# A change to a kernel

A Trainium2 kernel in raw Bass. Each change is traced through the code before it is run; then its result is given, and at the end why.

## The inputs

From the reference program:

~~~python
D_MODEL = 2048
BATCH = 1
SEQ = 256
DEPTH = 1
HEAD_DIM = 64
D_MIX = D_MODEL
N_MIX_HEADS = D_MIX // HEAD_DIM
N_CONV_GROUPS = N_MIX_HEADS // 4
N_FOX_HEADS = (N_MIX_HEADS - N_CONV_GROUPS) // 2
N_NSA_HEADS = N_MIX_HEADS - N_CONV_GROUPS - N_FOX_HEADS
NSA_GROUP = 4
N_NSA_KV = N_NSA_HEADS // NSA_GROUP
D_FOX = N_FOX_HEADS * HEAD_DIM
D_NSA = N_NSA_HEADS * HEAD_DIM
D_NSA_KV = N_NSA_KV * HEAD_DIM
D_CONV = N_CONV_GROUPS * HEAD_DIM
IN_SPLITS = (D_FOX, D_FOX, D_FOX, N_FOX_HEADS,
             D_NSA, D_NSA_KV, D_NSA_KV, D_NSA_KV, D_NSA_KV, D_NSA_KV, D_NSA_KV, 3 * N_NSA_HEADS,
             D_CONV, D_CONV)
D_IN = sum(IN_SPLITS)
D_FF = 4 * D_MODEL
Q_BLOCK = 128
CMP_LEN = 32
CMP_STRIDE = 16
SEL_LEN = 64
N_SEL = 16
WINDOW = 512
CONV_WIDTH = 31
N_BUCKETS = 32
MAX_DISTANCE = 128
EPS = 1e-6
NEG = -1e30
BIG = 1e9
kernel_name = "hybrid_fox_nsa_conformer_adaln_trunk"
_drawn_inputs = setup_inputs
def setup_inputs(seed: int = 0) -> dict:
    key = jax.random.key(seed)
    ks = jax.random.split(key, 24)
    n = jax.random.normal
    f32 = jnp.float32
    L, Dh = CMP_LEN, HEAD_DIM
    return {
        "x": n(ks[0], (BATCH, SEQ, D_MODEL), f32),
        "c": n(ks[1], (BATCH, D_MODEL), f32),
        "w_mod": n(ks[2], (DEPTH, D_MODEL, 6 * D_MODEL), f32) * (0.5 * D_MODEL ** -0.5),
        "b_mod": n(ks[3], (DEPTH, 6 * D_MODEL), f32) * 0.02,
        "norm1_g": 1.0 + 0.05 * n(ks[4], (DEPTH, D_MODEL), f32),
        "w_in": n(ks[5], (DEPTH, D_MODEL, D_IN), f32) * D_MODEL ** -0.5,
        "b_f": jax.random.uniform(ks[6], (DEPTH, N_FOX_HEADS), f32, 3.0, 6.0),
        "w_cmp_k": n(ks[7], (DEPTH, L, Dh, Dh), f32) * (L * Dh) ** -0.5,
        "w_cmp_v": n(ks[8], (DEPTH, L, Dh, Dh), f32) * (L * Dh) ** -0.5,
        "pos_cmp": n(ks[9], (DEPTH, L, Dh), f32) * 0.5,
        "conv_w": n(ks[10], (DEPTH, CONV_WIDTH, D_CONV), f32) * CONV_WIDTH ** -0.5,
        "conv_b": n(ks[11], (DEPTH, D_CONV), f32) * 0.02,
        "conv_ln_g": 1.0 + 0.05 * n(ks[12], (DEPTH, D_CONV), f32),
        "conv_ln_b": n(ks[13], (DEPTH, D_CONV), f32) * 0.02,
        "w_out": n(ks[14], (DEPTH, D_MIX, D_MODEL), f32) * D_MIX ** -0.5,
        "norm2_g": 1.0 + 0.05 * n(ks[15], (DEPTH, D_MODEL), f32),
        "w_mlp1": n(ks[16], (DEPTH, D_MODEL, D_FF), f32) * D_MODEL ** -0.5,
        "w_mlp2": n(ks[17], (DEPTH, D_FF, D_MODEL), f32) * D_FF ** -0.5,
        "rel_bias": n(ks[18], (N_BUCKETS, N_NSA_HEADS), f32) * 0.5,
        "final_g": 1.0 + 0.05 * n(ks[19], (D_MODEL,), f32),
    }
def setup_inputs(seed=0):
    import zlib
    import numpy as np
    out = dict(_drawn_inputs(seed))
    spreads = {}
    factors = {'norm1_g': 6.885,
     'b_f': 4.004,
     'conv_b': 29.718,
     'conv_ln_g': 24.863,
     'conv_ln_b': 62.929,
     'rel_bias': 2.702,
     'norm2_g': 4.973,
     'pos_cmp': 3.029}
    for name, (base, spread) in spreads.items():
        noise = np.random.default_rng([zlib.crc32(name.encode()), seed]).standard_normal(out[name].shape)
        drawn = base * np.exp(spread * noise) if base else spread * noise
        out[name] = __import__('jax').numpy.asarray(drawn.astype(out[name].dtype))
    for name, factor in factors.items():
        out[name] = (out[name] * factor).astype(out[name].dtype)
    return out
~~~

## The kernel

This version passes the check below. Parts that the changes do not touch are left out, as marked.

~~~python
import math
from contextlib import ExitStack
import numpy as np
import concourse.bass as bass
from concourse import mybir
P = 128
D = 2048
S = 256
TT = S // P
KT = D // P
FF = 4 * D
HD = 64
NFOX = 12
NNSA = 12
# ... lines 15 to 22 left out
GW = 512
# ... lines 24 to 28 left out
QUARTERS = 4
HALVES = 8
# ... lines 31 to 60 left out
G_OUT = N_IN
G_MLP = G_OUT + 4
# ... lines 63 to 71 left out
FOX_STEPS = NFOX + 1
# ... lines 73 to 79 left out
OUT_PAIR = (1, 0, 2, 3)
EARLY_PAIR = (None, None, 1, 0)
OUT_END = [last_half(i, range(8)) for i in range(4)]
EARLY_END = [last_half(i, range(3)) for i in range(4)]
LAST_OUT = IN_HALVES + OUT_HALVES - 1
BY_TILE = 4
RAW_B = (1, 2, 3)
PRE_ITEMS = 4
# ... lines 88 to 98 left out
NSA_TURN = NSA_SLOT + AHEAD
# ... lines 100 to 118 left out
def pairs(step):
    first, count, t = (0, NFOX, step) if step < FOX_STEPS else (NFOX, 2 * NNSA, step - FOX_STEPS)
# ... lines 121 to 145 left out
FIRST_UP += [(i, j) for j in range(4, 8) for i in range(4)]
UP_PAIR = (0, 1, 2, 3)
END_ORDER = (4, 5, 6, 7, 0, 1, 2, 3)
# ... lines 149 to 154 stand in the diff
def view(ap, dims, shift=0):
    return bass.AP(ap.tensor, ap.offset + shift, [list(ap.ap[0])] + [list(d) for d in dims])
def build(nc, x_d, c_d, wmod_d, bcol_d, bmod_d, n1_d, n2_d, fg_d, main_d, tail_d, bf_d, wck_d, wcv_d, pos_d,
          convw_d, convb_d, lng_d, lnb_d, rel_d, onehot_d, out_d):
# ... lines 159 to 164 stand in the diff
            return where.enter_context(nc.sbuf_tensor(name, shape, dt))
        def sem(name):
            return ctx.enter_context(nc.semaphore(name))
        raw = [sb(f"raw{i}", [P, 4 * GW]) for i in range(4)]
        w_hi = [sb(f"w_hi{i}", [P, 2 * GW], f32r) for i in range(4)]
# ... lines 170 to 175 stand in the diff
        tri = sb("tri", [P, P])
        causal = sb("causal", [P, S])
        neg_id = sb("neg_id", [P, NFOX])
# ... lines 179 to 216 left out
        def at(name, start, shape, dt=f32):
            return nc.alloc_sbuf_tensor_at(name, shape, dt, offset=arena_at + start)
        def in_hold(name, start, shape, dt=f32):
            return nc.alloc_sbuf_tensor_at(name, shape, dt, offset=hold_at + start)
        K = 1024
# ... lines 222 to 254 left out
        f_split = at("f_split", AT_XN + 20 * K, [P, 3 * P], f32r)
        fox_hi = at("fox_hi", 0, [P, 6, S], f32r)
        fox_lo = at("fox_lo", 6 * K, [P, 6, S], f32r)
# ... lines 258 to 263 stand in the diff
        xn2 = at("xn2", 48 * K, [P, TT, D])
        late = at("late", 48 * K, [P, 2, D])
        late_raw = [at(f"late_raw{i}", start, [P, D]) for i, start in enumerate((0, 8 * K, 32 * K, 40 * K))]
        h2_f = [at(f"h2_f{i}", 64 * K + 2 * K * i, [P, 2 * S]) for i in range(2)]
        upd = at("upd", 64 * K, [P, TT * GW])
        relu = at("relu", 64 * K, [P, 4 * S])
        u_hi = at("u_hi", 0, [P, KT, S], f32r)
# ... lines 271 to 276 stand in the diff
        rstd_b = in_hold("rstd_b", 30 * K, [P, S])
        p_cmp_t = z_t[:, 21:24, :]
        var_b, root_b, inv_b, newton_b = (conv_in[:, i, 0:S] for i in range(4))
        quad = [ctx.enter_context(nc.psum_tensor(f"quad{i}", [P, 4 * GW], f32)) for i in range(2)]
        pair = [quad[i // 2][:, i % 2 * 2 * GW:(i % 2 + 1) * 2 * GW] for i in range(4)]
# ... lines 282 to 293 left out
        raw_full = [sem(f"raw_full{i}") for i in range(4)]
        mod_full = [sem(f"mod_full{i}") for i in range(2)]
        late_full = [sem(f"late_full{i}") for i in range(4)]
        hi_done = sem("hi_done")
        lo_done = sem("lo_done")
        pe_half = sem("pe_half")
        evac_act = sem("evac_act")
        evac_dve = sem("evac_dve")
# ... lines 302 to 314 left out
        raw_ps = sem("raw_ps")
# ... lines 316 to 322 left out
        xn_ok = sem("xn_ok")
        xn_act = sem("xn_act")
        late_ok = sem("late_ok")
        last_sum = sem("last_sum")
# ... lines 327 to 336 left out
        u_ready = sem("u_ready")
        dve_c = sem("dve_c")
# ... lines 339 to 383 left out
        up_used = sem("up_used")
        up_square = sem("up_square")
# ... lines 386 to 390 left out
        x2_sum = sem("x2_sum")
        fg_in = sem("fg_in")
        y_gain = sem("y_gain")
# ... lines 394 to 400 stand in the diff
            by_feature = bank[:, :].rearrange("p (k t) -> p k t", k=4)
            if g == CA:
                return [(conv_in[:, :, CONV_W - 1:], by_feature)]
            if g == CG:
                return [(conv_y[:, :, :], by_feature)]
            by_token = bank[:, :].rearrange("p (t n) -> p t n", t=TT)
# ... lines 407 to 435 left out
        def _(sp):
            def weights(g, q):
                sp.wait_ge(lo_done, (g - 1) * 8 + 2 * q + 2)
                sp.dma_start(raw[q][:, :], main_d[g * 4 + q, :, :]).then_inc(raw_full[q], 16)
            def modulation(m, slot):
                sp.wait_ge(mod_step, m)
                sp.dma_start(mod_raw[slot][:, :], wmod_d[m, :, :]).then_inc(mod_full[slot], 16)
            def late_modulation(j):
                if j >= LATE_SLOTS:
                    sp.wait_ge(mod_step, MOD_LATE + j - LATE_SLOTS + 2)
                dst, full, _ = late_buffer(j)
# ... lines 447 to 455 left out
            def early_modulation(m, steps):
                sp.wait_ge(mod_step, steps)
                dst, full, _ = mod_buffer(m)
# ... lines 459 to 473 left out
            def small_loads():
# ... lines 475 to 479 left out
                for dst, src in loads:
                    sp.dma_start(dst, src).then_inc(small_in, 16)
            def next_quarter(r):
                sp.wait_ge(lo_done, 2 * (r - 4) + 2)
                g, q = IN_QUARTERS[r] if r < N_IN_Q else (None, None)
                if g == TL:
                    sp.dma_start(raw[r % 4][:, 0:4 * TAIL], tail_d[q, :, :]).then_inc(raw_full[r % 4], 16)
                else:
                    sp.dma_start(raw[r % 4][:, :], main_d[r, :, :]).then_inc(raw_full[r % 4], 16)
# ... lines 489 to 491 left out
            for turn, (half, _) in enumerate(TURNS):
# ... lines 493 to 502 left out
                if turn == X2_TURN:
                    sp.wait_ge(mt_ps, 6)
                    for tt in range(TT):
                        sp.dma_start(x2[:, tt, 0:2 * GW], x_d[tt * P:(tt + 1) * P, 0:2 * GW]).then_inc(x2_in, 16)
                    late_modulation(3)
                if turn == NSA_TURN + 12:
                    sp.wait_ge(pe_half, max(EARLY_END[2:] + [last_half(i, range(3)) for i in range(2)]))
                    late_modulation(2)
            sp.wait_ge(x2_sum, 3)
            sp.wait_ge(pe_half, IN_HALVES + OUT_HALVES - 3)
            late_modulation(4)
            late_modulation(5)
            m = MOD_LATE + LATE_SLOTS
            def mlp_loads(q):
# ... lines 517 to 523 stand in the diff
                    weights(G_MLP + n // 8 + 1, n // 2 % 4)
                for _ in range(LATE_LOADS.get(n, 0)):
                    late_modulation(m - MOD_LATE)
                    m += 1
# ... lines 528 to 537 stand in the diff
                        sp.wait_ge(done, 2 * tt + n + 1)
                        cols = slice(*parts[n])
                        sp.dma_start(out_d[tt * P:(tt + 1) * P, cols], y_out[tt][:, cols]).then_inc(y_out_s, 16)
            sp.wait_ge(y_out_s, 8 * 16)
        @block.gpsimd
        def _(pool):
# ... lines 544 to 567 left out
            nc.gpsimd.memset(bias_p[:, :], NEG).then_inc(consts, 1)
            def compressed_zeros():
                pool.wait_ge(pe_half, IN_HALVES)
                pool.wait_ge(mt_ps, 3)
# ... lines 572 to 577 stand in the diff
                    for i in (2, 3):
                        pool.wait_ge(early_scaled, i - 1)
                        pool.dma_start(early[i - 2][:, :].rearrange("p (t n) -> p t n", t=TT),
                                       x_d[:, i * GW:(i + 1) * GW].rearrange("(t p) n -> p t n", p=P),
                                       accum_op=ALU.add).then_inc(early_x, 16)
                a = acc[1 - s]
                pool.wait_ge(mod_step, (1, MOD_G2 + 1)[s])
# ... lines 585 to 590 stand in the diff
            act.wait_ge(c_in, 16)
            A(c_tmp[:, :], c_col[:, :], ACT.Sigmoid).then_inc(c_sig, 1)
            def sqrt_table(n):
# ... lines 594 to 604 left out
            for n in range(2):
                act.wait_ge(c_ps, n + 1)
                cols = slice(n * (D // 2), (n + 1) * (D // 2))
                A(acc[0][:, cols], quad[0][:, cols], ACT.Copy).then_inc(c_row, 1)
# ... lines 609 to 611 left out
            def scale_x(half):
                act.wait_ge(rstd_ok, 1)
                cols = slice(half * (D // 2), (half + 1) * (D // 2))
                for tt in range(TT):
                    A(x_a[:, tt, cols], x_a[:, tt, cols], ACT.Copy, scale=rstd[:, tt:tt + 1]).then_inc(xn_ok, 1)
            def copy_x(b):
                act.wait_ge(xt_ps, b + 1)
                A(xn_t[:, 2 * b:2 * b + 2, :], aux[b % 2][:, :].rearrange("p (k t) -> p k t", k=2),
                  ACT.Copy).then_inc(xt_ok, 1)
            def weight_hi(g, j, width=GW, end=False):
                act.wait_ge(raw_full[j // 2], (g + 1) * 16)
                dst = end_hi[j - 4] if end else w_hi[j % 4]
# ... lines 624 to 629 stand in the diff
                act.wait_ge(col_ok, b + 1)
                act.wait_ge(xt_ok, b + 1)
                if b >= 2:
# ... lines 633 to 637 left out
                A(act_hi[:, 2 * b:2 * b + 2, :], h_f[b % 2][:, :].rearrange("p (k t) -> p k t", k=2), ACT.Copy)\
                    .then_inc(h_hi, 1)
            def bias_rows():
                act.wait_ge(consts, 1)
                act.wait_ge(bias_ps, 1)
                A(bias_p[:, P - 1:P - 1 + S], aux[3][0:NNSA, 0:S], ACT.Copy, scale=SCALE).then_inc(bias_row, 1)
                act.wait_ge(bias_row, 1)
                act.dma_start(bias_scratch[:, :], bias_p[:, :]).then_inc(bias_out, 16)
            def copy_result(u):
                act.wait_ge(pe_half, UNIT_END[u])
# ... lines 648 to 717 left out
            for turn, (half, step) in enumerate(TURNS):
# ... lines 719 to 735 left out
                if step is not None:
                    scored, transposed, _ = pairs(step)
# ... lines 738 to 768 left out
                if turn in (NSA_TURN - PRE_ITEMS + 1, NSA_TURN - PRE_ITEMS + 2):
                    part = turn - NSA_TURN + PRE_ITEMS - 1
# ... lines 771 to 822 left out
            def normalized(b):
# ... lines 824 to 826 left out
                else:
                    act.wait_ge(xt_ps, KT // 2 + b - KT // 4 + 1)
                    A(late_tile(b), aux[b % 2][:, :], ACT.Copy).then_inc(late_ok, 1)
            def first_relu(i):
                if i:
                    act.wait_ge(u_ready, i)
                A(relu[:, :], pair[UP_PAIR[i]][:, :], ACT.Relu).then_inc(up_used, 1)
            def copy_rest(q, i):
                act.wait_ge(u_ready, q * 4 + i)
                banks = quad[i % 2][:, :].rearrange("p (m h t) -> p m h t", m=4, h=2)
                A(relu[:, :].rearrange("p (k t) -> p k t", k=4), banks[:, :, 1, :], ACT.Copy).then_inc(up_copy, 1)
            def cast_up(q, i):
                act.wait_ge(up_square, q * 4 + (i - 3))
# ... lines 840 to 842 left out
            for n in range(4, 8 * HALVES):
# ... lines 844 to 849 left out
                for i in range(4):
                    if n == relu_half(i):
                        act.wait_ge(pe_half, G_MLP * 8 + 28 + i + 1)
                        first_relu(i)
                weight_hi(G_MLP + n // 8, n % 8)
            def mlp_quarter(q, final=False):
                for i in range(8):
                    g = q * 8 + (G_MLP + i)
                    for j in range(HALVES):
                        if j == 4 and 1 <= i <= 4:
                            act.wait_ge(pe_half, g * 8)
# ... lines 861 to 866 stand in the diff
                        if final and (i, j) == (5, 2):
                            act.wait_ge(pe_mod, 5)
                            for cg in range(4):
                                A(acc[0][:, cg * GW:(cg + 1) * GW], aux[cg][:, :], ACT.Copy)\
# ... lines 871 to 876 stand in the diff
                            squares(2, 2, SUMS - 1, mod_raw)
            with act.Fori(1, QUARTERS - 1) as q:
                mlp_quarter(q)
            mlp_quarter(QUARTERS - 1, final=True)
# ... lines 881 to 895 left out
        def _(pe):
            mm = nc.tensor.matmul
            def feature_rows(par, j, k, kk, begin, end):
                for m in range(4):
                    out = pair[par][:, m * S:(m + 1) * S]
                    cols = slice(kk * GW + m * P, kk * GW + (m + 1) * P)
                    hi, lo = w_hi[j % 4][:, cols], w_lo[j % 4][:, cols]
# ... lines 903 to 906 left out
            def merged_rows(par, j, k, kk, begin, end):
                for m in range(4):
                    out = quad[par][:, m * GW:(m + 1) * GW]
                    cols = slice(kk * GW + m * P, kk * GW + (m + 1) * P)
                    mm(out, w_hi[j % 4][:, cols], act_both[:, k, :, :].rearrange("p h t -> p (h t)"),
                       start=begin, stop=False, skip_group_check=True)
                    last = mm(out[:, 0:S], w_lo[j % 4][:, cols], act_hi[:, k, :], start=False, stop=end,
                              skip_group_check=True)
                return last
            def token_rows(par, j, k, kk, a_hi, a_lo, begin, end, width=GW, tiles=range(TT), weights=None):
                for tt in tiles:
                    out = pair[par][:, tt * GW:tt * GW + width]
                    cols = slice(kk * width, (kk + 1) * width)
# ... lines 920 to 928 stand in the diff
                    pe.wait_ge(lo_done, g * 8 + (j + 1))
                    for kk in range(2):
                        k = 2 * j + kk
                        last = merged_rows(par, j, k, kk, k == 0, k == KT - 1)
                    last.then_inc(pe_half, 1)
            def down_group(q, cg, gates=False):
                g = q * 8 + (G_MLP + 4 + cg)
                for j in range(HALVES):
                    if gates and j == 6:
                        pe.wait_ge(up_used, 4 * QUARTERS)
                        pe.wait_ge(mod_step, 6 * KT + 1)
                        rows(0, [aux[n][:, :] for n in range(4)])
                    pe.wait_ge(u_ready, q * 4 + (j // 2 + 1))
                    pe.wait_ge(lo_done, g * 8 + (j + 1))
# ... lines 943 to 948 stand in the diff
                for tt in range(TT):
                    for n, j in enumerate(END_ORDER):
                        if tt == 0:
                            pe.wait_ge(u_ready, (QUARTERS - 1) * 4 + (j // 2 + 1))
                            pe.wait_ge(lo_done, g * 8 + (n + 1))
                        weights = (w_hi[j], w_lo[j]) if j < 4 else (end_hi[j - 4], end_lo[j - 4])
# ... lines 955 to 959 left out
            def half_in(n):
                u, j = HALF_AT[n]
                g, q0, nq, at, opened, closed = UNITS[u]
                if j == 0 and opened and BEFORE[u] is not None:
                    if BEFORE[u] in COPIED:
                        pe.wait_ge(evac_act, COPIED.index(BEFORE[u]) + 1)
                    else:
                        pe.wait_ge(evac_add, ADDED.index(BEFORE[u]) + 1)
                pe.wait_ge(h_ready, 2 * q0 + j + 1)
                pe.wait_ge(lo_done, n + 1)
                for kk in range(2):
                    k = 4 * q0 + 2 * j + kk
                    begin = opened and j == kk == 0
                    end = closed and j == 2 * nq - 1 and kk == 1
# ... lines 974 to 977 left out
                last.then_inc(pe_half, 1)
# ... lines 979 to 989 left out
            def x_transposes(b):
                pe.wait_ge(xn_ok, TT if b < KT // 4 else 2 * TT)
# ... lines 992 to 1003 left out
            def half_out(n, tiles=range(TT)):
# ... lines 1005 to 1020 left out
                hi, lo = (fox_hi, fox_lo) if j < 3 else (nsa_hi, nsa_lo) if j < 6 else (conv_hi, conv_lo)
                for kk in range(2):
                    begin = kk == 0 and (j == 0 or i >= 2 and j == 6)
                    end = kk == 1 and n + 1 in (OUT_END[i], EARLY_END[i] if i >= 2 else None)
# ... lines 1025 to 1267 left out
            def first_half():
                pe.wait_ge(first_hi, 2 * TT)
                pe.wait_ge(lo_done, G_MLP * 8 + 1)
                for k in range(2):
                    for m in range(4):
                        out = pair[UP_PAIR[0]][:, m * S:(m + 1) * S]
                        cols = slice(k * GW + m * P, k * GW + (m + 1) * P)
                        mm(out, w_hi[0][:, cols], act_hi[:, k, :], start=k == 0 and m % 2 == 0, stop=False,
                           skip_group_check=True)
                        mm(out, w_lo[0][:, cols], act_hi[:, k, :], start=False, stop=False, skip_group_check=True)
                pe.wait_ge(h2_ready, 1)
                for k in range(2):
                    for m in range(4):
                        out = pair[UP_PAIR[0]][:, m * S:(m + 1) * S]
                        cols = slice(k * GW + m * P, k * GW + (m + 1) * P)
                        last = mm(out, w_hi[0][:, cols], act_lo[:, k, :], start=False, stop=False,
                                  skip_group_check=True)
                last.then_inc(pe_half, 1)
            def first_up():
# ... lines 1287 to 1290 left out
                pe.wait_ge(evac_dve, 4)
                first_half()
                for n, (i, j) in enumerate(FIRST_UP):
# ... lines 1294 to 1304 left out
                    pe.wait_ge(lo_done, G_MLP * 8 + n + 1)
                    for kk in range(2):
                        k = 2 * j + kk
                        last = feature_rows(UP_PAIR[i], n, k, kk, k == 0, k == KT - 1)
                    last.then_inc(pe_half, 1)
# ... lines 1310 to 1316 stand in the diff
            for cg in range(4):
                pe.wait_ge(up_used, cg + 1)
                down_group(0, cg)
# ... lines 1320 to 1327 stand in the diff
                if cg == 2:
                    pe.wait_ge(gate_row, 8)
                down_group(QUARTERS - 1, cg, cg == 0)
            last_down_group()
        @block.vector
        def _(dve):
# ... lines 1334 to 1336 left out
            def link(ins):
                ins.then_inc(dve_c, 1)
                chain[0] += 1
                dve.wait_ge(dve_c, chain[0])
            def weight_lo(g, j, width=GW, last=None):
                dve.wait_ge(hi_done, g * 8 + ((j if last is None else last) + 1))
                end = last is not None and j >= 4
                hi, lo = (end_hi[j - 4], end_lo[j - 4]) if end else (w_hi[j % 4], w_lo[j % 4])
                TTn(lo[:, 0:2 * width], block_half(raw, j, width), hi[:, 0:2 * width].bitcast(f32), ALU.subtract)\
                    .then_inc(lo_done, 1)
# ... lines 1347 to 1352 left out
            def modulation_row(m, k, gate, src, full, arrivals, first=False):
# ... lines 1354 to 1358 left out
                STT(out, src[:, :], c_act[:, bass.ds(k, 1)], out, ALU.mult, ALU.add).then_inc(mod_step, 1)
# ... lines 1360 to 1365 left out
            def scale_shift(first, count, done, gain, at):
# ... lines 1367 to 1369 left out
                STT(scale_h[:, at:at + count], view(m_sum[:, cols], [[2, count]], 1), 1.0, gain[:, at:at + count],
                    ALU.add, ALU.mult).then_inc(col_ok, 1)
# ... lines 1372 to 1458 left out
            def outputs(unit):
# ... lines 1460 to 1463 left out
                bank = view(o_bank, [[4 * HD, TT], [HD, 4], [1, HD]])
# ... lines 1465 to 1498 left out
            def mix_lo(n):
                dve.wait_ge(mt_hi, n + 1)
                hi, lo, k = (fox_hi, fox_lo, 2 * n) if n < 3 else (nsa_hi, nsa_lo, 2 * n - 6)
# ... lines 1502 to 1517 left out
            def last_residual(tt):
                cols = slice(3 * GW, 4 * GW)
                bank = bank3[OUT_PAIR[3]]
# ... lines 1521 to 1577 left out
            for turn, (half, step) in enumerate(TURNS):
# ... lines 1579 to 1585 left out
                if step is not None:
                    scored, _, summed = pairs(step)
# ... lines 1588 to 1621 left out
                if turn == F_SLOT + AHEAD:
# ... lines 1623 to 1627 left out
                    for base in (0, HD):
                        sums, rest = spare[base:base + NFOX, 0:3 * P], base + HD // 2
# ... lines 1630 to 1733 left out
            TS(xn2[:, 0, NORM_LATE], x2[:, 0, NORM_LATE], rstd[:, 0:1], None, ALU.mult).then_inc(xn_ok, 1)
            def first_square(i):
                tiles = slice(4 * i, 4 * i + 4)
                r3 = relu[:, :].rearrange("p (k t) -> p k t", k=4)
                dve.wait_ge(up_used, i + 1)
                TTn(relu[:, :], relu[:, :], relu[:, :], ALU.mult).then_inc(u_step, 1)
                dve.wait_ge(u_step, 2 * i + 1)
                v.tensor_copy(u_hi[:, tiles, :], r3).then_inc(u_step, 1)
                dve.wait_ge(u_step, 2 * i + 2)
                TTn(u_lo[:, tiles, :], r3, u_hi[:, tiles, :].bitcast(f32), ALU.subtract).then_inc(u_ready, 1)
            def up_sum(q, i):
# ... lines 1745 to 1747 left out
                TTn(r3, r3, banks[:, :, 0, :], ALU.add).then_inc(up_used, 1)
                dve.wait_ge(up_used, q * 4 + (i + 1))
                STT(relu[:, :], relu[:, :], 0.0, relu[:, :], ALU.max, ALU.mult).then_inc(up_square, 1)
            def up_rest(q, i):
                tiles = slice(4 * i, 4 * i + 4)
                dve.wait_ge(u_cast, q * 4 + (i - 3))
                TTn(u_lo[:, tiles, :], relu[:, :].rearrange("p (k t) -> p k t", k=4),
                    u_hi[:, tiles, :].bitcast(f32), ALU.subtract).then_inc(u_ready, 1)
            def down_sum(q, cg, first=False):
                cols = slice(cg * GW, (cg + 1) * GW)
                dve.wait_ge(pe_half, q * 64 + 8 * (G_MLP + 4 + cg + 1))
                if first:
                    v.tensor_copy(y[:, :, cols], bank3[cg]).then_inc(evac_dve, 1)
# ... lines 1761 to 1767 stand in the diff
                    cols = slice(cg * GW, (cg + 1) * GW)
                    link(TTn(y[:, :, cols], y[:, :, cols], view(acc[0][:, cols], [[0, TT], [1, GW]]), ALU.mult))
                    TTn(x2[:, :, cols], x2[:, :, cols], y[:, :, cols], ALU.add).then_inc(x2_sum, 1)
                    yield
# ... lines 1772 to 1777 stand in the diff
                TTn(x2[:, :, cols], x2[:, :, cols], upd3, ALU.add).then_inc(x2_sum, 1)
                dve.wait_ge(x2_sum, 8 + cg + 1)
                TTn(y[:, :, cols], x2[:, :, cols], view(acc[1][:, cols], [[0, TT], [1, GW]]), ALU.mult)\
# ... lines 1781 to 1802 stand in the diff
                            gate2_row(q, i)
            def gate2_row(q, i, first=False):
                modulation_row(q * 4 + (5 * KT + i), q * 4 + i, 1, mod_raw[i % 2], mod_full[i % 2],
                               q * 32 + 16 * (MOD_USES[MOD_LATE - 2] + 3 + i // 2 + 1), first)
# ... lines 1807 to 1809 left out
            for n in range(4, 8 * HALVES):
# ... lines 1811 to 1817 left out
                if n % 8 == 4 and n // 8 >= 5:
                    down_sum(0, n // 8 - 5, first=True)
                weight_lo(G_MLP + n // 8, n % 8)
                if n in LATE_MODS:
                    j = LATE_AHEAD + LATE_MODS.index(n)
                    modulation_column(MOD_LATE + j, *late_buffer(j))
                if n in LATE_SCALE:
                    at, count, done = LATE_SCALE[n]
# ... lines 1826 to 1835 stand in the diff
                dve.wait_ge(x2_sum, SUMS - 1)
                for n in range(2):
                    cols, bank = end_half(n), slice(n * (GW // 2), (n + 1) * (GW // 2))
                    link(TTn(upd3[:, tt, bank], bank3[3][:, tt, bank], acc[0][:, cols], ALU.mult))
                    TTn(x2[:, tt, cols], x2[:, tt, cols], upd3[:, tt, bank], ALU.add).then_inc(end_sum, 1)
                cols = slice(3 * GW, 4 * GW)
                dve.wait_ge(end_sum, 2 * tt + 2)
                TTn(y[:, tt, cols], x2[:, tt, cols], acc[1][:, cols], ALU.mult).then_inc(y_gain, 1)
            def last_rms(tt):
# ... lines 1845 to 1848 left out
                STT(mean_sq[:, at], ssq_end[:, tt, 1:2], 1.0 / D, part_ms[:, at], ALU.mult, ALU.add).then_inc(dve_ms, 1)
# ... lines 1850 to 1867 left out
def blocks(w):
    n = w.shape[1] // GW
    return w.reshape(4, 4, P, n, GW).transpose(3, 0, 2, 1, 4).reshape(n * 4, P, 4 * GW)
def by_partition(a, tiles):
    return np.ascontiguousarray(np.asarray(a).reshape(tiles, P).T)
def kernel(x, c, w_mod, b_mod, norm1_g, w_in, b_f, w_cmp_k, w_cmp_v, pos_cmp, conv_w, conv_b, conv_ln_g,
# ... lines 1874 to 1888 left out
    at = dict(zip(names, np.split(w_in, np.cumsum(sizes)[:-1], axis=1)))
# ... lines 1890 to 1895 left out
    w1, w2 = np.asarray(w_mlp1)[0], np.asarray(w_mlp2)[0]
    w_o = blocks(np.asarray(w_out)[0]).reshape(16, P, 2, 2 * GW).transpose(0, 2, 1, 3).reshape(32, P, 2 * GW)
    w_o = w_o[[8 * i + j for i, j in OUT_ITEMS]].reshape(16, 2, P, 2 * GW).transpose(0, 2, 1, 3).reshape(16, P, 4 * GW)
    w_i = np.stack([quarters[g][q] for g, q in IN_QUARTERS])
    w_i[:4] = w_i[:4].reshape(4, P, 2, 2 * GW).transpose(2, 0, 1, 3).reshape(4, 2, P, 2 * GW).transpose(0, 2, 1, 3)\
        .reshape(4, P, 4 * GW)
    stream = [w_i, w_o]
    first_up = blocks(w1[:, :D]).reshape(16, P, 2, 2 * GW).transpose(0, 2, 1, 3).reshape(32, P, 2 * GW)
# ... lines 1904 to 1910 stand in the diff
        "c": by_partition(c, KT),
        "w_mod": np.concatenate([w_h1, mod[:, g1].reshape(KT, P, D), w_h2, mod[:, g2].reshape(KT, P, D)]),
        "b_mod_cols": np.concatenate([b_h1, b_h2], axis=1),
# ... lines 1914 to 1916 left out
        "final_g": np.asarray(final_g).reshape(1, D),
        "w_main": np.concatenate(stream),
# ... lines 1919 to 1943 left out
~~~

## The check

Each version is built for the chip and then run in the instruction-level simulator with its race detector on. The run must end, and the outputs must be finite and agree with the reference within bounds. A version can fail by a data race, a semaphore race, a deadlock, NaN or inf, wrong values, a read of memory that it has not written, or a refusal by the build. The simulator fills memory that was never written with NaN and refuses most reads of bytes that still belong to an earlier tile.

## Change 1, to the kernel above

~~~diff
--- before.py
+++ after.py
@@ -149,6 +149,12 @@
 LATE_SCALE = {6: (8, 2, MOD_LATE + 4), 12: (10, 2, MOD_LATE + 8), 18: (12, 2, MOD_LATE + 12), 24: (14, 2, MOD_G2)}
 LATE_H = {13: 4, 17: 5, 21: 6, 26: 7}
 G2_ROW_AT = (42, 47, 53, 59)
+HW = GW // 2
+SPLIT_HALVES = (1, 3, 5)
+N_SPLIT = len(SPLIT_HALVES)
+SPLIT_QUARTERS = range(1, QUARTERS - 1)
+def split_of(cg, j):
+    return cg * N_SPLIT + SPLIT_HALVES.index(j)
 def relu_half(i):
     return 32 + 2 * i
 H_AT = {12: 2, 20: 3, 27: 4, 33: 5, 39: 6, 45: 7}
@@ -159,6 +165,7 @@
     f32, f32r = mybir.dt.float32, mybir.dt.float32r
     ALU, ACT, AX = mybir.AluOpType, mybir.ActivationFunctionType, mybir.AxisListType
     bias_scratch = nc.dram_tensor("bias_scratch", (NNSA, BPAD), f32, kind="Internal").ap()
+    x2_scratch = nc.dram_tensor("x2_scratch", (P, TT * D), f32, kind="Internal").ap()
     ctx = ExitStack()
     with ctx:
         def sb(name, shape, dt=f32, where=ctx):
@@ -170,6 +177,7 @@
         w_lo = [sb(f"w_lo{i}", [P, 2 * GW], f32r) for i in range(4)]
         mod_raw = [sb(f"mod_raw{i}", [P, D]) for i in range(2)]
         acc = [sb(f"acc{i}", [P, D]) for i in range(2)]
+        acc_at, mod_at = nc.sbuf_base - 4 * D, nc.sbuf_base - 16 * D
         ident = sb("ident", [P, P])
         ones = sb("ones", [P, P])
         ones_conv = sb("ones_conv", [P, P])
@@ -258,6 +266,7 @@
         conv_hi = at("conv_hi", 38 * K, [P, CT, S], f32r)
         conv_lo = in_hold("conv_lo", 28 * K, [P, CT, S], f32r)
         early = [at("early2", 32 * K, [P, TT * GW]), sb("early3", [P, TT * GW])]
+        early_at = nc.sbuf_base - 4 * TT * GW
         p_cmp = at("p_cmp", AT_XN, [P, TT, NNSA, 32])
         s_cmp = at("s_cmp", AT_XN + 3 * K, [P, TT, NNSA, 16])
         x2 = at("x2", 16 * K, [P, TT, D])
@@ -271,6 +280,15 @@
         u_lo = at("u_lo", 32 * K, [P, KT, S], f32r)
         y = at("y", 48 * K, [P, TT, D])
         y_out = [raw[i] for i in range(2)]
+        def split_parts(name, starts, width):
+            sums = [nc.alloc_sbuf_tensor_at(f"{name}_sum{i}", [P, width], f32, offset=start + 4 * width)
+                    for i, start in enumerate(starts)]
+            hi, lo = ([nc.alloc_sbuf_tensor_at(f"{name}_{part}{i}", [P, width], f32r, offset=start + 4 * width * n)
+                       for i, start in enumerate(starts)] for n, part in enumerate(("hi", "lo")))
+            return sums, hi, lo
+        shared = at("shared", 16 * K, [P, 4, 2 * GW])
+        t_sum, t_hi, t_lo = split_parts("t", [mod_at + 4 * D * i for i in range(2)], 2 * GW)
+        s_sum, s_hi, s_lo = split_parts("s", [early_at, acc_at, acc_at + 8 * GW], GW)
         end_hi = [in_hold(f"end_hi{i}", 4 * K * i, [P, 2 * GW], f32r) for i in range(4)]
         end_lo = [in_hold(f"end_lo{i}", 16 * K + 4 * K * i, [P, 2 * GW], f32r) for i in range(4)]
         x_r = {b: in_hold(f"x_r{b}", (22 + 2 * b) * K, [P, 2 * S]) for b in RAW_B}
@@ -394,7 +412,20 @@
         y_ok = sem("y_ok")
         y_ok_act = sem("y_ok_act")
         y_out_s = sem("y_out_s")
+        x2_saved = sem("x2_saved")
+        x2_back = sem("x2_back")
+        shared_zero = sem("shared_zero")
+        shared_used = sem("shared_used")
+        s_made = sem("s_made")
+        s_cast = sem("s_cast")
+        s_split = sem("s_split")
+        t_step = sem("t_step")
+        t_made = sem("t_made")
+        t_cast = sem("t_cast")
+        t_done = sem("t_done")
         N_SMALL = 7
+        def half_end(q, i, j):
+            return (q * 8 + (G_MLP + i)) * 8 + (j + 1)
         def block_half(tensor, j, width):
             return tensor[(j // 2) % 4][:, (j % 2) * 2 * width:(j % 2 + 1) * 2 * width]
         def results_of(g, bank):
@@ -517,7 +548,13 @@
                 for i in range(8):
                     for r in range(4):
                         weights(q * 8 + (G_MLP + i), r)
-                        if i < 4 and r == 1:
+                        if isinstance(q, int) and (i, r) == (3, 3):
+                            sp.wait_ge(shared_used, 1)
+                            sp.dma_start(x2[:, :, :].rearrange("p t n -> p (t n)"), x2_scratch[:, :])\
+                                .then_inc(x2_back, 16)
+                        if i < 4 and r == 3:
+                            if i < 2:
+                                sp.wait_ge(pe_half, half_end(q, -1, SPLIT_HALVES[-1]))
                             modulation(q * 4 + (5 * KT + i), i % 2)
             for n in range(8 * HALVES):
                 if n % 2 and n // 2 + 4 < 4 * HALVES:
@@ -528,10 +565,15 @@
                 if n in (25, 26) + G2_ROW_AT[0:2]:
                     modulation(m, m % 2)
                     m += 1
-            sp.wait_ge(evac_dve, 4)
+                if n == 20:
+                    sp.wait_ge(x2_sum, 4)
+                    sp.wait_ge(last_sum, 1)
+                    sp.dma_start(x2_scratch[:, :], x2[:, :, :].rearrange("p t n -> p (t n)")).then_inc(x2_saved, 16)
+            with sp.Fori(1, QUARTERS - 1) as q:
+                mlp_loads(q)
+            sp.wait_ge(pe_half, half_end(QUARTERS - 1, -1, SPLIT_HALVES[-1]))
             sp.dma_start(acc[1][:, :], fg_d.to_broadcast([P, D])).then_inc(fg_in, 16)
-            with sp.Fori(1, QUARTERS) as q:
-                mlp_loads(q)
+            mlp_loads(QUARTERS - 1)
             for tt in range(TT):
                 for n in range(2):
                     for parts, done in ((DVE_PARTS, y_ok), (ACT_PARTS, y_ok_act)):
@@ -572,6 +614,12 @@
                 for dst, value in ((k_cmp[:, :, :], 0.0), (v_cmp_t[:, :, :], 0.0), (v_cmp[:, :, :], 0.0),
                                    (s_cmp[:, :, :, :], NEG), (p_cmp[:, :, :, 16:32], 0.0)):
                     nc.gpsimd.memset(dst, value).then_inc(zeros, 1)
+            def shared_zeros():
+                pool.wait_ge(x2_saved, 16)
+                pool.wait_ge(xn_ok, 2 * TT + 1)
+                pool.wait_ge(xn_act, 1)
+                pool.wait_ge(raw_ps, len(RAW_B))
+                nc.gpsimd.memset(shared[:, :, :], 0.0).then_inc(shared_zero, 1)
             for s in range(2):
                 if s:
                     compressed_zeros()
@@ -585,6 +633,8 @@
                 nc.gpsimd.memset(a[:, :], 0.0).then_inc(acc_zero, 1)
                 pool.wait_ge(acc_zero, s + 1)
                 pool.dma_start(a[0:1, :], bmod_d[s:s + 1, :]).then_inc(acc_init[s], 16)
+                if s:
+                    shared_zeros()
         @block.scalar
         def _(act):
             A = nc.scalar.activation
@@ -624,6 +674,18 @@
                 if not end and not (isinstance(g, int) and g == 0 and j < 4):
                     act.wait_ge(pe_half, g * 8 + j - 3)
                 A(dst[:, 0:2 * width], block_half(raw, j, width), ACT.Copy).then_inc(hi_done, 1)
+            def split_hi(q, i, j):
+                g = q * 8 + (G_MLP + i)
+                act.wait_ge(raw_full[j // 2], (g + 1) * 16)
+                act.wait_ge(pe_half, g * 8 + j - 3)
+                A(w_hi[j % 4][:, HW:4 * HW], block_half(raw, j, GW)[:, HW:4 * HW], ACT.Copy).then_inc(hi_done, 1)
+            def combined_hi(q, i, j):
+                n = split_of(i - 4, j)
+                act.wait_ge(t_made, q * 4 * N_SPLIT + (n + 1 - 4 * N_SPLIT))
+                A(t_hi[n % 2][:, :], t_sum[n % 2][:, :], ACT.Copy).then_inc(t_cast, 1)
+            def sums_hi(q, i):
+                act.wait_ge(s_made, q * N_SPLIT + (i + 1 - N_SPLIT))
+                A(s_hi[i][:, :], s_sum[i][:, :], ACT.Copy).then_inc(s_cast, 1)
             def weight_hi_in(n):
                 weight_hi(n // 8, n % 8, TAIL if n < IN_HALVES and UNITS[HALF_AT[n][0]][0] == TL else GW)
             def scale_shift(b):
@@ -861,6 +923,8 @@
                             copy_rest(q, i - 1)
                         if j == 6 and 1 <= i <= 4:
                             cast_up(q, i - 1)
+                        if j == 7 and 1 <= i <= N_SPLIT and not final:
+                            sums_hi(q, i - 1)
                         if final and (i, j) in ((6, 3), (6, 7)):
                             n = ((6, 3), (6, 7)).index((i, j))
                             squares(2, n, SUMS - 3 + n, mod_raw)
@@ -871,6 +935,9 @@
                                     .then_inc(gate_row, 1)
                         if final and i == 7:
                             weight_hi(g, END_ORDER[j], end=END_ORDER[j] >= 4)
+                        elif i >= 4 and j in SPLIT_HALVES and not final:
+                            split_hi(q, i, j)
+                            combined_hi(q, i, j)
                         else:
                             weight_hi(g, j)
                         if final and (i, j) == (7, 7):
@@ -920,9 +987,9 @@
                     hi, lo = weights if weights else (w_hi[j % 4], w_lo[j % 4])
                     hi, lo = hi[:, cols], lo[:, cols]
                     t_hi, t_lo = a_hi[:, k, tt * P:(tt + 1) * P], a_lo[:, k, tt * P:(tt + 1) * P]
-                    mm(out, t_hi, hi, start=begin, stop=False)
-                    mm(out, t_hi, lo, start=False, stop=False)
-                    last = mm(out, t_lo, hi, start=False, stop=end)
+                    mm(out, t_hi, hi, start=begin, stop=False, skip_group_check=True)
+                    mm(out, t_hi, lo, start=False, stop=False, skip_group_check=True)
+                    last = mm(out, t_lo, hi, start=False, stop=end, skip_group_check=True)
                 return last
             def up_group(g, par):
                 for j in range(HALVES):
@@ -943,6 +1010,44 @@
                     for kk in range(2):
                         k = 2 * j + kk
                         last = token_rows(cg, j, k, kk, u_hi, u_lo, k == 0, k == KT - 1)
+                    last.then_inc(pe_half, 1)
+            def split_half(q, cg, j):
+                n = split_of(cg, j)
+                first, last = j == SPLIT_HALVES[0], j == SPLIT_HALVES[-1]
+                bank = quad[cg % 2]
+                plain, mixed = ([bank[:, (4 * h + m) * HW:(4 * h + m + 1) * HW] for m in range(4)] for h in range(2))
+                b11, b21, b22 = ((w_hi[j % 4][:, m * HW:(m + 1) * HW], w_lo[j % 4][:, m * HW:(m + 1) * HW])
+                                 for m in range(1, 4))
+                t1, t3, t2, t4 = ((t_hi[n % 2][:, m * HW:(m + 1) * HW], t_lo[n % 2][:, m * HW:(m + 1) * HW])
+                                  for m in range(4))
+                a11, a12, a22 = ((u_hi[:, 2 * j + k, tt * P:(tt + 1) * P], u_lo[:, 2 * j + k, tt * P:(tt + 1) * P])
+                                 for tt, k in ((0, 0), (0, 1), (1, 1)))
+                s1, s3, s2, s4 = ((s_hi[j // 2][:, m * P:(m + 1) * P], s_lo[j // 2][:, m * P:(m + 1) * P])
+                                  for m in range(4))
+                def product(out, a, b, begin=False):
+                    mm(out, a[0], b[0], start=begin, stop=False, skip_group_check=True)
+                    mm(out, a[0], b[1], start=False, stop=False, skip_group_check=True)
+                    return mm(out, a[1], b[0], start=False, stop=last, skip_group_check=True)
+                pe.wait_ge(s_split, q * N_SPLIT + (j // 2 + 1 - N_SPLIT))
+                product(mixed[0], a11, b11, first)
+                product(plain[0], a12, b21)
+                product(plain[1], s4, b22)
+                pe.wait_ge(t_done, q * 4 * N_SPLIT + (n + 1 - 4 * N_SPLIT))
+                product(mixed[1], s2, t2)
+                product(mixed[2], s1, t1, first)
+                product(mixed[3], s3, t3)
+                return product(plain[2], a22, t4)
+            def split_group(q, cg):
+                g = q * 8 + (G_MLP + 4 + cg)
+                for j in range(HALVES):
+                    pe.wait_ge(u_ready, q * 4 + (j // 2 + 1))
+                    pe.wait_ge(lo_done, g * 8 + (j + 1))
+                    if j in SPLIT_HALVES:
+                        last = split_half(q, cg, j)
+                    else:
+                        for kk in range(2):
+                            k = 2 * j + kk
+                            last = token_rows(2 * (cg % 2), j, k, kk, u_hi, u_lo, k == 0, k == KT - 1)
                     last.then_inc(pe_half, 1)
             def last_down_group():
                 g = N_GROUPS - 1
@@ -1310,7 +1415,7 @@
             def mlp_up(q):
                 with pe.Fori(0, 2) as i:
                     for par in range(2):
-                        pe.wait_ge(evac_dve, q * 4 + (2 + 2 * par))
+                        pe.wait_ge(evac_dve, q * 4 + (3 + par))
                         pe.wait_ge(up_used, q * 4 + i * 2 + (par - 1))
                         up_group(q * 8 + i * 2 + (G_MLP + par), par)
             first_up()
@@ -1320,8 +1425,11 @@
             with pe.Fori(1, QUARTERS - 1) as q:
                 mlp_up(q)
                 for cg in range(4):
-                    pe.wait_ge(up_used, q * 4 + (3 + cg // 2))
-                    down_group(q, cg)
+                    if cg < 2:
+                        pe.wait_ge(up_used, q * 4 + (3 + cg))
+                    else:
+                        pe.wait_ge(evac_dve, q * 4 + (4 + cg - 1))
+                    split_group(q, cg)
             mlp_up(QUARTERS - 1)
             for cg in range(3):
                 pe.wait_ge(up_used, (QUARTERS - 1) * 4 + (3 + cg // 2))
@@ -1761,7 +1869,70 @@
                 else:
                     dve.wait_ge(evac_dve, q * 4 + (cg + 1))
                     TTn(y[:, :, cols], y[:, :, cols], bank3[cg], ALU.add).then_inc(evac_dve, 1)
+            def split_sum(q, cg):
+                cols = slice(cg * GW, (cg + 1) * GW)
+                bank = quad[cg % 2]
+                dve.wait_ge(pe_half, half_end(q, 4 + cg, HALVES - 1))
+                dve.wait_ge(shared_zero, 1)
+                TTn(shared[:, cg, :], shared[:, cg, :], bank[:, 2 * GW:4 * GW], ALU.add)
+                TTn(y[:, :, cols], y[:, :, cols], bank[:, 0:2 * GW].rearrange("p (t n) -> p t n", t=TT), ALU.add)\
+                    .then_inc(evac_dve, 1)
+            def token_sums(q, i):
+                dve.wait_ge(up_square, q * 4 + (i - 3))
+                r4 = relu[:, :].rearrange("p (k t) -> p k t", k=4)
+                a11, a21, a12, a22 = (r4[:, 2 + k, tt * P:(tt + 1) * P] for k, tt in ((0, 0), (0, 1), (1, 0), (1, 1)))
+                s1, s3, s2, s4 = (s_sum[i][:, m * P:(m + 1) * P] for m in range(4))
+                link(TTn(s1, a21, a22, ALU.add))
+                TTn(s3, a11, a21, ALU.subtract)
+                link(TTn(s2, s1, a11, ALU.subtract))
+                TTn(s4, a12, s2, ALU.subtract).then_inc(s_made, 1)
+            def sums_lo(q, i):
+                dve.wait_ge(s_cast, q * N_SPLIT + (i + 1 - N_SPLIT))
+                TTn(s_lo[i][:, :], s_sum[i][:, :], s_hi[i][:, :].bitcast(f32), ALU.subtract).then_inc(s_split, 1)
+            def weight_sums(q, i, j):
+                n = split_of(i - 4, j)
+                g = q * 8 + (G_MLP + i)
+                dve.wait_ge(raw_full[j // 2], (g + 1) * 16)
+                if j < SPLIT_HALVES[2]:
+                    if i > 4:
+                        dve.wait_ge(pe_half, half_end(q, i - 1, j + 2))
+                else:
+                    dve.wait_ge(pe_half, half_end(q, i, SPLIT_HALVES[0]))
+                half = block_half(raw, j, GW)
+                t1, t3, t2, t4 = (t_sum[n % 2][:, m * HW:(m + 1) * HW] for m in range(4))
+                link(TTn(view(t_sum[n % 2][:, :], [[HW, 2], [1, HW]]), view(half, [[3 * HW, 2], [1, HW]]),
+                         view(half, [[-HW, 2], [1, HW]], HW), ALU.subtract))
+                link(TTn(t2, half[:, 3 * HW:4 * HW], t1, ALU.subtract))
+                TTn(t4, half[:, 2 * HW:3 * HW], t2, ALU.subtract).then_inc(t_made, 1)
+            def split_lo(q, i, j):
+                n = split_of(i - 4, j)
+                g = q * 8 + (G_MLP + i)
+                dve.wait_ge(hi_done, g * 8 + (j + 1))
+                TTn(w_lo[j % 4][:, HW:4 * HW], block_half(raw, j, GW)[:, HW:4 * HW],
+                    w_hi[j % 4][:, HW:4 * HW].bitcast(f32), ALU.subtract).then_inc(lo_done, 1)
+                dve.wait_ge(t_cast, q * 4 * N_SPLIT + (n + 1 - 4 * N_SPLIT))
+                TTn(t_lo[n % 2][:, :], t_sum[n % 2][:, :], t_hi[n % 2][:, :].bitcast(f32), ALU.subtract).then_inc(t_done, 1)
+            def shared_sums():
+                parts = shared[:, :, :].rearrange("p g (m n) -> p g m n", m=4)
+                m1, m6, m5, m7 = (parts[:, :, m, :] for m in range(4))
+                y4 = y[:, :, :].rearrange("p t (g n) -> p t g n", g=4)
+                link(TTn(m6, m6, m1, ALU.add))
+                yield
+                link(TTn(m7, m7, m6, ALU.add))
+                yield
+                link(TTn(y4[:, 0, :, :], y4[:, 0, :, :], shared[:, :, 0:GW], ALU.add))
+                yield
+                y5 = y4.rearrange("p t g (h n) -> p t g h n", h=2)
+                link(TTn(y5[:, 1, :, :, :], y5[:, 1, :, :, :], view(shared[:, :, :], [[2 * GW, 4], [0, 2], [1, HW]], 3 * HW),
+                         ALU.add))
+                yield
+                last = y5[:, :, :, 1, :]
+                TTn(last, last, view(shared[:, :, :], [[0, TT], [2 * GW, 4], [1, HW]], 2 * HW), ALU.add)\
+                    .then_inc(shared_used, 1)
+                dve.wait_ge(shared_used, 1)
+                yield
             def gate_y():
+                dve.wait_ge(x2_back, 16)
                 dve.wait_ge(gate_row, 8)
                 dve.wait_ge(evac_dve, 4 + 4 * (QUARTERS - 1))
                 for cg in range(4):
@@ -1772,6 +1943,7 @@
             def down_last(cg):
                 cols = slice(cg * GW, (cg + 1) * GW)
                 done = 4 * QUARTERS + cg + 1
+                dve.wait_ge(fg_in, 16)
                 dve.wait_ge(pe_half, 8 * (N_GROUPS - 4 + cg + 1))
                 gated(bank3[cg], acc[0], cols, 8 + cg)
                 dve.wait_ge(evac_dve, done)
@@ -1781,22 +1953,39 @@
                     .then_inc(y_gain, 1)
             def mlp_quarter(q, final=False):
                 gating = gate_y()
+                sharing = shared_sums()
                 for i in range(8):
                     for j in range(HALVES):
+                        split = not final and i >= 4 and j in SPLIT_HALVES
+                        if not final and i >= 4 and j + 1 in SPLIT_HALVES[0:2]:
+                            weight_sums(q, i, j + 1)
+                        if split and j == SPLIT_HALVES[2]:
+                            weight_sums(q, i, j)
+                        if final and (i, j) in ((0, 6), (1, 2), (1, 4), (2, 2), (2, 4)):
+                            next(sharing)
                         if final and (i, j) in ((6, 0), (6, 4), (7, 6)):
                             down_last(((6, 0), (6, 4), (7, 6)).index((i, j)))
                         if j == 4 and i >= 5 and not final:
-                            down_sum(q, i - 5)
+                            split_sum(q, i - 5)
                         if j == 4 and i == 0:
-                            down_sum(q - 1, 3, isinstance(q, int) and q == 1)
+                            if q == 1:
+                                down_sum(0, 3, True)
+                            else:
+                                split_sum(q - 1, 3)
                         if j == 5 and 1 <= i <= 4:
                             up_sum(q, i - 1)
+                        if j == 6 and 1 <= i <= N_SPLIT and not final:
+                            token_sums(q, i - 1)
                         if j == 6 and 1 <= i <= 4:
                             up_rest(q, i - 1)
+                        if j == 7 and 1 <= i <= N_SPLIT and not final:
+                            sums_lo(q, i - 1)
                         if final and (i, j) in ((5, 4), (5, 5), (5, 6), (5, 7)):
                             next(gating)
                         if final and i == 7:
                             weight_lo(N_GROUPS - 1, END_ORDER[j], last=j)
+                        elif split:
+                            split_lo(q, i, j)
                         else:
                             weight_lo(q * 8 + (G_MLP + i), j)
                         if i < 4 and j == 3:
@@ -1826,10 +2015,8 @@
                     scale_shift(KT + at, count, done, n2, at)
                 if n in G2_ROW_AT:
                     gate2_row(0, G2_ROW_AT.index(n), n == G2_ROW_AT[0])
-            mlp_quarter(1)
-            with dve.Fori(2, QUARTERS - 1) as q:
+            for q in SPLIT_QUARTERS:
                 mlp_quarter(q)
-            dve.wait_ge(fg_in, 16)
             mlp_quarter(QUARTERS - 1, final=True)
             def last_rows(tt):
                 dve.wait_ge(end_tile, tt + 1)
@@ -1904,7 +2091,13 @@
     first_up = first_up[[8 * i + j for i, j in FIRST_UP]].reshape(16, 2, P, 2 * GW).transpose(0, 2, 1, 3)
     stream += [first_up.reshape(16, P, 4 * GW), blocks(w2[:D])]
     for q in range(1, QUARTERS):
-        stream += [blocks(w1[:, q * D:(q + 1) * D]), blocks(w2[q * D:(q + 1) * D])]
+        down = blocks(w2[q * D:(q + 1) * D])
+        if q in SPLIT_QUARTERS:
+            down = down.reshape(4, 8 // 2, P, 2, 4, HW)
+            for j in SPLIT_HALVES:
+                down[:, j // 2, :, j % 2] = down[:, j // 2, :, j % 2][:, :, [1, 0, 2, 3]]
+            down = down.reshape(16, P, 4 * GW)
+        stream += [blocks(w1[:, q * D:(q + 1) * D]), down]
     w_cmp = [np.asarray(w)[0].reshape(2, CMP_STRIDE, HD, HD).transpose(0, 2, 1, 3) for w in (w_cmp_k, w_cmp_v)]
     host = {
         "x": np.asarray(x).reshape(S, D),
~~~

### Trace

1. The diff in order.
   - Constants: `SPLIT_HALVES = (1, 3, 5)`, `N_SPLIT` 3, `SPLIT_QUARTERS` 1 and 2.
   - Memory: DRAM `x2_scratch`; offsets `acc_at`, `mod_at`, `early_at`; `shared` at 16 K of the arena (bytes of `x2`); t parts over `mod_raw`; s parts over `early3` and `acc[1]`.
   - Eleven semaphores and `half_end`.
   - SP: modulation loads move to r == 3 with a `pe_half` wait; `x2` is saved and restored; `final_g` loads later.
   - Pool: zeroes `shared`. ACT: `split_hi`, `combined_hi`, `sums_hi`.
   - PE: `split_half`, `split_group`, changed `evac_dve` waits, `skip_group_check`.
   - DVE: `split_sum`, `token_sums`, `sums_lo`, `weight_sums`, `split_lo`, `shared_sums`; quarters unrolled in Python.
   - Host: blocks of the split halves reordered `[1, 0, 2, 3]`.

2. Algebra. The raw half holds b12, b11, b21, b22. `weight_sums` reads blocks 0 and 3, minus blocks 1 and 0: t1 = b12-b11, t3 = b22-b12; then t2 = b22-t1 and t4 = b21-t2. Tokens: s1 = a21+a22, s3 = a11-a21, s2 = s1-a11, s4 = a12-s2. The mixed banks hold a11·b11, s2·t2, s1·t1, s3·t3; plain receives a12·b21, s4·b22 and a22·t4. `shared_sums` adds m1 to C11, m1+m6+m5 to C12, m1+m6+m7 to C21 and that plus m5 to C22. This is Winograd's form with the right signs. `r4[:, 2 + k]` is k tile 4i+2+k = 2j+k for j = 2i+1, which agrees with `u_hi[:, 2 * j + k]`.

3. PSUM bits. The plain banks start at j = 0 through `token_rows`. At j = 1 `product(mixed[0], a11, b11, first)` clears the bank that mixed[0] and mixed[1] share. mixed[1] comes later without start, finds clear bits and overwrites, as the Trainium skill's PSUM page states. mixed[2] and mixed[3] do the same in the fourth bank. Later halves accumulate. Right.

4. Addresses. `mod_raw` and `acc` are four 8192-byte tensors, so `nc.sbuf_base - 16 * D` (32768) is `mod_raw[0]` and `- 4 * D` is `acc[1]`. A t part has hi at 0..4095, with sum and lo both at 4096..8191; the subtraction into lo is in place at equal addresses. The s parts take 4096 bytes each: one fills `early3`, two fill `acc[1]`. `acc[1]` was free once `evac_dve` reached 4, by the removed SP wait, and DVE itself raises that count before `token_sums`.

5. Slot reuse of t. n uses slot n % 2; the previous user is n-2. For j = 1 that is the previous group's j = 3, for j = 3 its j = 5: `half_end(q, i - 1, j + 2)`. For j = 5 it is the same group's j = 1: `half_end(q, i, SPLIT_HALVES[0])`. At i = 4 the previous bytes were gate rows read by DVE, and their loads for i < 2 waited for PE's last split half. Across quarters `token_sums` follows `split_sum(q - 1, 3)`, which waits for PE's whole group. Ordered.

6. Does any wait cycle? At (4,5) DVE's `weight_sums` comes before `up_sum(q, 3)` and waits for PE half 1 of cg 0. PE needs `up_used` 4q+3, from `up_sum(q, 2)` at (3,5), plus `lo_done`, `t_done` and `s_split` of earlier steps. All are issued. cg 2 needs `evac_dve` 4q+5, from `split_sum(q, 0)` at (5,4), before DVE's wait at (7,0). SP's modulation at r == 3 is issued before DVE needs it at j == 3 of that group, because `weights(g, 3)` waits only for group g-1. No cycle.

7. `x2`. Save waits `x2_sum` 4 and `last_sum` 1; zeroing waits for the save, `xn_ok` 5, `xn_act` and `raw_ps` 3. The norm lines that read `x2` are partly left out. Restore waits `shared_used`; `gate_y` waits `x2_back` 16. `acc[1]` gets `final_g` after PE's last s read, and `down_last` waits `fg_in`. Five `next(sharing)` calls match five yields, so `shared_used` is reached at (2,4) and SP passes at (3,3).

8. PSUM hand-over. `mlp_up` par 0 waits `evac_dve` 4q+3, which frees quad[0] after cg 2; par 1 waits 4q+4, which frees quad[1] after cg 3. DVE reads quad[1] at (0,4) while PE is on quad[0]. No collision.

9. Same-engine read after write on DVE. The Trainium skill's VectorE page says that the drain does not make such a read safe and that the compiler treats it as needing a semaphore. It also reports that one intervening DVE op removed the stale read it measured; that observation is not a semaphore order. Inside the new helpers, `link` stands between dependent operations, and `sums_lo` and the t part of `split_lo` get their order back through ACT.

10. `split_sum` drops the `dve.wait_ge(evac_dve, q * 4 + (cg + 1))` that `down_sum` had before adding to `y`. For `split_sum(2, cg)` the earlier write is `split_sum(1, cg)`. PE's par 1 wait, `evac_dve` 12 at q = 2, covers all of them, and DVE then waits for PE's `pe_half`. Both `y` and `shared` are ordered there through PE.

11. Is the last `split_sum` ordered before `shared_sums`? In the final quarter (0,4) runs `split_sum(2, 3)`: `TTn(shared[:, cg, :], ...)` without an increment, then the `y` add raising `evac_dve` to 16. Two `weight_lo` follow, at j = 4 and j = 5. Then (0,6) runs `link(TTn(m6, m6, m1, ALU.add))`, which reads `shared[:, 3, 0:512]` as part of all four groups. The wait inside `link` comes after this instruction.

12. What DVE waits on in between is `hi_done` for halves 4 and 5 of final group 0. ACT's half 5 waits `pe_half` g*8+2, so PE half 1. PE entered that group with `evac_dve` 4*3+3 = 15, while the write in question belongs to count 16. PE half 1 needs `lo_done` only for halves 0 and 1, which DVE issued before (0,4). ACT's `raw_full` leads back to SP waits on `lo_done` of the preceding group. No path carries count 16 or a later DVE completion. The read has only queue order, with two unrelated subtractions between. The later `y` reads are covered by the first link, so the gap is this one instruction.

13. Weighing. Algebra, PSUM bits, slots and waits for progress agree. The one open access is the `shared` read at final (0,6). In this kernel dependent DVE operations carry a `link` or self-wait even across long distances, such as `gate_y`'s `evac_dve` wait, which fits a detector that wants a semaphore. If it accepts the order of one engine's queue, the version passes. The forecast is a data race on `shared`, held with moderate confidence.

Verdict before the run: it fails with a data race (chance of passing: 42 in 100).

### Result

The version failed with a data race.

~~~text
RaceCondition: Single-core race (core 0)
READ(shared_108) without proper synchronization with prior op WRITE(shared_108) which is DVE instruction #1036, but this READ is only synchronized with DVE instructions through #1032.
Prior Instruction I-11116 : DVE TensorTensor wait:S[shared_zero]>=1 out=[dt.float32@shared_108_set+3072:[[4096, 128], [1, 1024]]] in=[dt.float32@shared_108_set+3072:[[4096, 128], [1, 1024]], dt.float32@quad1_set+1024:[[2048, 128], [1, 1024]]] op=AluOpType.add 
Current Instruction I-11122 : DVE TensorTensor out=[dt.float32@shared_108_set+256:[[4096, 128], [1024, 4], [1, 256]]] in=[dt.float32@shared_108_set+256:[[4096, 128], [1024, 4], [1, 256]], dt.float32@shared_108_set:[[4096, 128], [1024, 4], [1, 256]]] op=AluOpType.add  update:S[dve_c]++1
~~~

## Trying a fix

Steps 11 and 12 found it: I-11116 (#1036) is `split_sum(2, 3)` writing `shared` from +3072, I-11122 the first `link` of `shared_sums`, synchronized only through #1032. The repair must supply a wait for `evac_dve` 16, raised by the following `y` add, before that `link`.

~~~diff
--- before.py
+++ after.py
@@ -1917,4 +1917,5 @@
                 m1, m6, m5, m7 = (parts[:, :, m, :] for m in range(4))
                 y4 = y[:, :, :].rearrange("p t (g n) -> p t g n", g=4)
+                dve.wait_ge(evac_dve, 4 * QUARTERS)
                 link(TTn(m6, m6, m1, ALU.add))
                 yield
~~~

The `y` add that raises `evac_dve` to 16 follows the `shared` add on the same in-order engine, so the wait covers both, and every later step of `shared_sums` follows it. DVE issues that add at (0,4), so the wait at (0,6) cannot deadlock, and count 17 comes only from `down_last`. The risk is a second fault in the unrun remainder, such as the restore of `x2` or the `final_g` load; those waits look complete. Chance of passing: 83 in 100.

The patched version passed the check.

The run confirms that the wait for `evac_dve` 16 closes the race and that no second fault follows in the check; the patched version was not run on a chip. It cures the fault: the wait covers the `shared` add, which precedes the `y` add on the same engine; the `y` add it also orders is read by later steps of `shared_sums`. The try says that the repair must wait for `evac_dve` 16, which is too strict: another semaphore raised by the `shared` add or by a later DVE compute instruction, and waited on before that `link`, would order the read as well. The forecast's claim about count 17 rests on `gated`, whose lines are left out.

## Why change 1 failed

The rule, from the message, is that queue order on VectorE does not order a write with a later read. The skill's VectorE page likewise says that the drain does not make a same-engine read-after-write safe. Before the change there was no `shared`: the down sums went into `y`, and `gate_y` waits for `evac_dve` 16 before it reads them.

On a chip (not run) the `y` add and two `weight_lo` subtractions stand between. The page measured that one intervening operation removed the stale read it saw, but that is an observation, so harm here is not settled.

The trace in hindsight. The forecast was right. Steps 11 and 12 decided it, and they hold. The open doubt of step 13, whether the checker accepts one engine's queue order, is settled for a write and a later read on VectorE: it does not. Step 10's reading, that the other sums into `y` and `shared` are ordered through PE, fits the pass of the patched version, which adds no wait there. Step 7 rested on left-out norm lines, and step 4's account of who raises `evac_dve` to 4 rested on left-out lines too; the patched version keeps those accesses and passed the check with the race detector on. The trace named no second fault, and the run showed none.

To carry over. When a change writes a buffer on VectorE and later reads it there, check that the last write, or a later compute instruction of the same engine, raises a semaphore which VectorE waits on before the first read, either itself or through another engine that waited on it, as PE does in step 10, or that an explicit drain stands between; a wait placed after that read orders only what follows.
